# One fewer plain gate/up tile before the seven-product MLP tiles, with the T operand preparation repacked into fewer slots

A Trainium2 kernel in raw Bass, reviewed for correctness before it was run.

## The reference

~~~python
import math
import jax, jax.numpy as jnp
from jax import lax
import numpy as np
D_MODEL = 2048
BATCH = 1
SEQ = 512
DEPTH = 1
GRID_W = 64
HEAD_DIM = 128
MIX_WIDTH = D_MODEL
NA_WIDTH = MIX_WIDTH // 2
DA_WIDTH = MIX_WIDTH - NA_WIDTH
NA_HEADS = NA_WIDTH // HEAD_DIM
DA_HEADS = DA_WIDTH // HEAD_DIM
DA_QK_DIM = HEAD_DIM // 2
NA_WIN_ROWS_MAX = 8
NA_WIN_COLS = 16
T5_BUCKETS = 32
T5_MAX_DIST = 128
D_FF = -(-8 * D_MODEL // (3 * 256)) * 256
Q_BLOCK = 128
EPS = 1e-6
PROJ_WIDTH = 3 * NA_WIDTH + 2 * DA_HEADS * 2 * DA_QK_DIM + DA_WIDTH
kernel_name = "hybrid_na_diffattn_adaln_block"
def rms_norm(x, g):
    xf = x.astype(jnp.float32)
    y = xf * lax.rsqrt(jnp.mean(xf * xf, axis=-1, keepdims=True) + EPS)
    return (y * g.astype(jnp.float32)).astype(x.dtype)
def neighbourhood_attention(q, k, v, rpb):
    B, S, H, dh = q.shape
    rows = S // GRID_W
    kr = min(NA_WIN_ROWS_MAX, rows)
    kc = NA_WIN_COLS
    qg = q.reshape(B, rows, GRID_W, H, dh)
    kg = k.reshape(B, rows, GRID_W, H, dh)
    vg = v.reshape(B, rows, GRID_W, H, dh)
    r = jnp.arange(rows)
    row_start = jnp.clip(r - kr // 2, 0, rows - kr)
    key_rows = row_start[:, None] + jnp.arange(kr)[None, :]
    k_band = kg[:, key_rows]
    v_band = vg[:, key_rows]
    cidx = jnp.arange(GRID_W)
    col_start = jnp.clip(cidx - kc // 2, 0, GRID_W - kc)
    in_win = (cidx[None, :] >= col_start[:, None]) & (cidx[None, :] < col_start[:, None] + kc)
    rel_r = key_rows - r[:, None] + NA_WIN_ROWS_MAX - 1
    rel_c = jnp.clip(cidx[None, :] - cidx[:, None], -(kc - 1), kc - 1) + NA_WIN_COLS - 1
    bias = rpb.astype(jnp.float32)[:, rel_r[:, None, :, None], rel_c[None, :, None, :]]
    s = jnp.einsum('brqhd,brjkhd->bhrqjk', qg, k_band).astype(jnp.float32) * (dh ** -0.5)
    s = s + bias[None]
    s = jnp.where(in_win[:, None, :], s, -jnp.inf)
    p = jax.nn.softmax(s.reshape(B, H, rows, GRID_W, kr * GRID_W), axis=-1)
    p = p.reshape(B, H, rows, GRID_W, kr, GRID_W).astype(v.dtype)
    o = jnp.einsum('bhrqjk,brjkhd->brqhd', p, v_band)
    return o.reshape(B, S, H * dh)
def t5_bucket(rel):
    nb = T5_BUCKETS // 2
    ret = jnp.where(rel > 0, nb, 0)
    n = jnp.abs(rel)
    max_exact = nb // 2
    nf = jnp.maximum(n, 1).astype(jnp.float32)
    large = max_exact + (jnp.log(nf / max_exact) / math.log(T5_MAX_DIST / max_exact)
                         * (nb - max_exact)).astype(jnp.int32)
    large = jnp.minimum(large, nb - 1)
    return ret + jnp.where(n < max_exact, n, large)
def differential_attention(q, k, v, t5_table, lam):
    B, S, H, _, dq = q.shape
    nblk = S // Q_BLOCK
    kpos = jnp.arange(S)
    q_blocks = jnp.moveaxis(q.reshape(B, nblk, Q_BLOCK, H, 2, dq), 1, 0)
    starts = jnp.arange(nblk) * Q_BLOCK
    table = t5_table.astype(jnp.float32)
    scale = dq ** -0.5
    def block_fn(args):
        qb, start = args
        qpos = start + jnp.arange(Q_BLOCK)
        bias = jnp.transpose(table[t5_bucket(kpos[None, :] - qpos[:, None])], (2, 0, 1))
        s = jnp.einsum('bqhmd,bkhmd->bhmqk', qb, k).astype(jnp.float32) * scale
        s = s + bias[None, :, None]
        p = jax.nn.softmax(s, axis=-1)
        a = (p[:, :, 0] - lam * p[:, :, 1]).astype(v.dtype)
        return jnp.einsum('bhqk,bkhd->bqhd', a, v)
    o = lax.map(block_fn, (q_blocks, starts))
    return jnp.moveaxis(o, 0, 1).reshape(B, S, H, v.shape[-1])
def setup_inputs(seed: int = 0) -> dict:
    key = jax.random.key(seed)
    ks = jax.random.split(key, 20)
    f32 = jnp.float32
    D = D_MODEL
    nrm = lambda k, shape, s: jax.random.normal(k, shape, f32) * s
    return {
        "x": nrm(ks[0], (BATCH, SEQ, D), 1.0),
        "c": nrm(ks[1], (BATCH, D), 1.0),
        "w_ada": nrm(ks[2], (DEPTH, D, 6 * D), 0.5 * D ** -0.5),
        "b_ada": nrm(ks[3], (DEPTH, 6 * D), 0.01),
        "norm1_g": 1.0 + nrm(ks[4], (DEPTH, D), 0.02),
        "w_in": nrm(ks[5], (DEPTH, D, PROJ_WIDTH), D ** -0.5),
        "na_rpb": nrm(ks[6], (DEPTH, NA_HEADS, 2 * NA_WIN_ROWS_MAX - 1, 2 * NA_WIN_COLS - 1), 0.5),
        "na_out_g": 1.0 + nrm(ks[7], (DEPTH, NA_WIDTH), 0.02),
        "da_lambda": nrm(ks[8], (DEPTH, 4, DA_QK_DIM), 0.1),
        "da_subln_g": 1.0 + nrm(ks[9], (DEPTH, HEAD_DIM), 0.02),
        "t5_table": nrm(ks[10], (T5_BUCKETS, DA_HEADS), 0.5),
        "w_out": nrm(ks[11], (DEPTH, MIX_WIDTH, D), MIX_WIDTH ** -0.5),
        "norm2_g": 1.0 + nrm(ks[12], (DEPTH, D), 0.02),
        "w_gate": nrm(ks[13], (DEPTH, D, D_FF), D ** -0.5),
        "w_up": nrm(ks[14], (DEPTH, D, D_FF), D ** -0.5),
        "w_down": nrm(ks[15], (DEPTH, D_FF, D), D_FF ** -0.5),
        "final_g": 1.0 + nrm(ks[16], (D,), 0.02),
    }
def reference(x, c, w_ada, b_ada, norm1_g, w_in, na_rpb, na_out_g, da_lambda, da_subln_g,
              t5_table, w_out, norm2_g, w_gate, w_up, w_down, final_g):
    B, S, D = x.shape
    cs = jax.nn.silu(c)
    o1 = NA_WIDTH
    o2 = o1 + NA_WIDTH
    o3 = o2 + NA_WIDTH
    o4 = o3 + DA_HEADS * 2 * DA_QK_DIM
    o5 = o4 + DA_HEADS * 2 * DA_QK_DIM
    for layer in range(DEPTH):
        mod = cs @ w_ada[layer] + b_ada[layer]
        sh1, sc1, g1, sh2, sc2, g2 = jnp.split(mod, 6, axis=-1)
        h = rms_norm(x, norm1_g[layer]) * (1 + sc1[:, None]) + sh1[:, None]
        proj = h @ w_in[layer]
        na_q = proj[..., :o1].reshape(B, S, NA_HEADS, HEAD_DIM)
        na_k = proj[..., o1:o2].reshape(B, S, NA_HEADS, HEAD_DIM)
        na_v = proj[..., o2:o3].reshape(B, S, NA_HEADS, HEAD_DIM)
        da_q = proj[..., o3:o4].reshape(B, S, DA_HEADS, 2, DA_QK_DIM)
        da_k = proj[..., o4:o5].reshape(B, S, DA_HEADS, 2, DA_QK_DIM)
        da_v = proj[..., o5:].reshape(B, S, DA_HEADS, HEAD_DIM)
        na_o = rms_norm(neighbourhood_attention(na_q, na_k, na_v, na_rpb[layer]), na_out_g[layer])
        lam_init = 0.8 - 0.6 * math.exp(-0.3 * layer)
        lp = da_lambda[layer].astype(jnp.float32)
        lam = jnp.exp(jnp.sum(lp[0] * lp[1])) - jnp.exp(jnp.sum(lp[2] * lp[3])) + lam_init
        da_o = differential_attention(da_q, da_k, da_v, t5_table, lam)
        da_o = (rms_norm(da_o, da_subln_g[layer]) * (1.0 - lam_init)).reshape(B, S, DA_WIDTH)
        mix = jnp.concatenate([na_o, da_o], axis=-1) @ w_out[layer]
        x = x + g1[:, None] * mix
        h2 = rms_norm(x, norm2_g[layer]) * (1 + sc2[:, None]) + sh2[:, None]
        ff = (jax.nn.silu(h2 @ w_gate[layer]) * (h2 @ w_up[layer])) @ w_down[layer]
        x = x + g2[:, None] * ff
    return rms_norm(x, final_g)
_drawn_inputs = setup_inputs
def setup_inputs(seed=0):
    import zlib
    import numpy as np
    out = dict(_drawn_inputs(seed))
    spreads = {}
    factors = {'b_ada': 3.978,
     'norm1_g': 8.0,
     'na_out_g': 8.0,
     'da_lambda': 5.745,
     'da_subln_g': 8.0,
     't5_table': 2.825,
     'norm2_g': 8.0,
     'final_g': 2.906}
    for name, (base, spread) in spreads.items():
        noise = np.random.default_rng([zlib.crc32(name.encode()), seed]).standard_normal(out[name].shape)
        drawn = base * np.exp(spread * noise) if base else spread * noise
        out[name] = __import__('jax').numpy.asarray(drawn.astype(out[name].dtype))
    for name, factor in factors.items():
        out[name] = (out[name] * factor).astype(out[name].dtype)
    return out
~~~

## The kernel before

This version passed the check below.

Parts that the change does not touch are left out, as marked.

~~~python
import math
from contextlib import ExitStack
import numpy as np
import concourse.bass as bass
from concourse import mybir
from concourse.alu_op_type import AluOpType as ALU
F32 = mybir.dt.float32
F32R = mybir.dt.float32r
ACT = mybir.ActivationFunctionType
AX = mybir.AxisListType
P = 128
D = 2048
S = 512
KT = D // P
QB = S // P
NH = 16
NAH = 8
GW = 64
WIN = 16
RR, RC = 15, 31
GR = S // GW
TC = GW // QB
SUB = 8
SW = SUB * GR
NSUB = GW // SUB
NA_FROM = (5, 3, 1, 0)
NA_WIDTH = (3, 4, 4, 3)
NA_SKIP = (0, 0, 0, SW)
FF = 5632
FT = FF // P
CH = 4
FC = FT // CH
HALF = KT // 2
PW = HALF * P
DK = (6, 5)
HS = S // 2
NPL = 4
FS = FT - NPL
NF = 7
CD = 2
FD = FT // CD
EPS = 1e-6
LAM_INIT = 0.8 - 0.6 * math.exp(-0.3 * 0)
BIG = 1e30
LAG = 1
BW = 2 * (NAH - 1) * GW
RAW_A, RAW_B = 6, 4
FIRST = 2
KA, KB = 8, 5
NK = KA + KB
HEAD0 = KT + 2 * KB
WO0 = 6 * NH
assert HEAD0 + 4 * NK == 6 * NK
AO = 8
ADA = {"na4": (6, -6), "da4": (2, 48 - 2 * (NAH + 1)), "da6": (8, 56 - 8 * NK)}
ADA_O = 72
MIX_POOL = 12
MLP0 = WO0 + 2 * KT
STR0 = MLP0 + 4 * NPL
DOWN0 = STR0 + NF * FS
GRP0 = NH + KT // 2
PAD = 64
SPLIT_NO = {"A11": 0, "A22": 2, "S3": 3, "S2": 4, "S1": 5, "A12": 6, "S4": 8}
FORM_SLOT = {"A11": 0, "A22": 1, "S2": 0, "S3": 3, "S1": 4, "A12": 1, "S4": 3}
FORM_RAW = {"A11": 0, "A22": 3, "S2": 3, "S3": 0, "S1": 2, "A12": 1, "S4": 1}
def bucket_starts():
    n = np.arange(S)
    large = 8 + np.floor(2 * np.log2(np.maximum(n, 1) / 8) + 1e-9).astype(int)
    b = np.where(n < 8, n, np.minimum(large, 15))
    return [int(np.argmax(b == t)) for t in range(16)] + [S]
def layer(nc, x, c, w_ada, b_ada, norm1_g, w_first, w_in, rpb, na_g, lam_p, sub_g, t5, w_out, norm2_g, w_gu, w_down,
          final_g, out):
    ctx = ExitStack()
    with ctx:
        def sb(name, cols, dt=F32, parts=P):
            return ctx.enter_context(nc.sbuf_tensor(name, [parts, cols], dt))
        def sem(name):
            return ctx.enter_context(nc.semaphore(name))
        def bank(name):
            return ctx.enter_context(nc.psum_tensor(name, [P, S], F32))
        h_at = (nc.sbuf_base + 31) // 32 * 32
        H = sb("H", 2 * KT * S, F32R)
        H_hi, H_lo = H[:, 0:KT * S], H[:, KT * S:2 * KT * S]
        x_at = (nc.sbuf_base + 31) // 32 * 32
        X = sb("X", KT * S)
        W_hi = sb("W_hi", 2 * PW, F32R)
        W_lo = sb("W_lo", 2 * PW, F32R)
        raw_at = (nc.sbuf_base + 31) // 32 * 32
        raw = sb("raw", RAW_A * PW)
        W2_hi = nc.alloc_sbuf_tensor_at("W2_hi", [P, PW], F32R, offset=raw_at + RAW_B * PW * 4)
        W2_lo = nc.alloc_sbuf_tensor_at("W2_lo", [P, PW], F32R, offset=raw_at + (RAW_B + 1) * PW * 4)
        sq_at = (nc.sbuf_base + 31) // 32 * 32
        sq = sb("sq", 2 * S)
        sqacc = sb("sqacc", S)
        root = sb("root", S)
        rstd = sb("rstd", S)
        ones = sb("ones", P)
        ident = sb("ident", P)
        modp = sb("modp", 6 * KT * 2)
        mod = sb("mod", 6 * KT)
        st = sb("st", 8)
        bT = sb("bT", 6 * KT)
        gn1, gn2, gfin = sb("gn1", KT), sb("gn2", KT), sb("gfin", KT)
        gna, gsub = sb("gna", NAH), sb("gsub", 1)
        s1, s2 = sb("s1", KT), sb("s2", KT)
        eps, root_warm = sb("eps", 1), sb("root_warm", 1)
        lams = sb("lams", 4 * 64)
        ldot, lexp, nlam = sb("ldot", 2), sb("lexp", 2), sb("nlam", 1)
        rs, rr = sb("rs", 8), sb("rr", 8)
        nmax = sb("nmax", 8)
        LINE = 128
        sb("line_pad", (-((nc.sbuf_base + 31) // 32 * 32) % LINE) // 4 or 16)
        overlay = (nc.sbuf_base + 31) // 32 * 32
        assert overlay % LINE == 0 and x_at % LINE == 0
        att = sb("att", 8192)
        q_lo, k_lo = sb("q_lo", S, F32R), sb("k_lo", S, F32R)
        adar = sb("adar", 2 * 1024)
        csb = sb("csb", D)
        TW = HALF * HS
        def form_pair(name, at):
            both = nc.alloc_sbuf_tensor_at(name, [P, 2 * TW], F32R, offset=at)
            return both[:, 0:TW], both[:, TW:2 * TW], nc.alloc_sbuf_tensor_at(name + "_f", [P, TW], F32, offset=at + 4 * TW)
        def hi_lo(hi, lo):
            return bass.AP(hi.tensor, hi.offset, [hi.ap[0], [lo.offset - hi.offset, 2], hi.ap[1]])
        assert sq_at == raw_at + RAW_B * PW * 4 + 4 * TW
        T1, T2, T3 = [form_pair(f"T{i + 1}", overlay + 8 * i * TW) for i in range(3)]
        T4 = form_pair("T4", raw_at + RAW_B * PW * 4)
        tail = nc.alloc_sbuf_tensor_at("tail", [P, 4 * HS], F32, offset=overlay + 24 * TW)
        Ea, Eb = tail[:, 0:S], tail[:, S:2 * S]
        p1s, u2, u3 = tail[:, 0:S], tail[:, 0:HS], tail[:, S:S + HS]
        H_f = nc.alloc_sbuf_tensor_at("H_f", [P, KT * S], F32, offset=h_at + KT * S * 4)
        gf = sb("gf", 2 * S)
        gate, ftile = gf[:, 0:S], gf[:, S:2 * S]
        gate_a, gate_b = gate[:, 0:HS], gate[:, HS:S]
        E0 = [att[:, S * q:S * q + S] for q in range(4)]
        E1 = [att[:, S * (4 + q):S * (5 + q)] for q in range(2)]
        split_att = nc.alloc_sbuf_tensor_at("split_att", [P, 7 * S], F32R, offset=overlay + 6 * S * 4)
        PT = [[split_att[:, S * (2 * i + w):S * (2 * i + w + 1)] for w in range(2)] for i in range(2)]
        q_hi, k_hi, V_hi = [split_att[:, S * i:S * (i + 1)] for i in (4, 5, 6)]
        vT = att[:, 13 * S:14 * S]
        V_low = nc.alloc_sbuf_tensor_at("V_low", [P, S], F32R, offset=x_at + (KT - 1) * S * 4)
        V_lo = V_low[:, :]
        bias = att[:, 14 * S:14 * S + BW]
        na_rows = bias[:, 0:4 * SW].rearrange("p (r e) -> p r e", r=GR)
        na_mid, na_left, na_right = [bias[:, at * SW:(at + n) * SW] for at, n in ((4, 4), (8, 3), (11, 3))]
        PN_hi, PN_lo = split_att[:, 0:2 * S], split_att[:, 2 * S:4 * S]
        first = [att[:, 1024 * s:1024 * s + 1024] for s in range(8)]
        mod_rows = [att[:, 2048 * s:2048 * s + 2048] for s in range(4)]
        sq1 = [sq[:, 0:S], sq[:, S:2 * S], gate, ftile]
        key_stage = [adar[:, S * s:S * s + S] for s in range(4)]
        key_land = raw[:, RAW_B * PW:RAW_B * PW + S]
        rpb_d = nc.dram_tensor("rpb_d", [2 * PAD + NAH * RR * RC], F32, kind="Internal")
        t5_d = nc.dram_tensor("t5_d", [NAH, 1024], F32, kind="Internal")
        f_d = nc.dram_tensor("f_d", [FT, P, S], F32, kind="Internal")
        keys_d = nc.dram_tensor("keys_d", [NK, P, S], F32, kind="Internal")
        PS = ctx.enter_context(nc.psum_tensor("PS", [P, 2 * S], F32))
        Pb = [bank("P0"), PS[:, 0:S]]
# ... lines 158 to 245 left out
        F_RUNS = ((0, 4), (4, 8), (8, 12), (12, 16), (16, 20), (20, 24), (24, 28),
# ... lines 247 to 260 left out
        SUM_PE = (5, 7, 9, 11, 13, 15)
        SUM_DVE = tuple(k for k in range(KT) if k not in SUM_PE)
        KEY_SLOTS = (0, 1, 4, 5)
        LATE_SLOTS = (2, 3, 0, 1)
# ... lines 265 to 273 left out
        PAIR_SRC = (0, 2, 1, 3)
# ... lines 275 to 809 left out
        def _(act):
# ... lines 811 to 975 left out
                    act.wait_ge(used, k - 1)
                r0 = KEY_SLOTS[k % 4] * PW
                act.activation(w_parts(k % 2)[0], raw[:, r0:r0 + PW], ACT.Copy).then_inc(hi_done, 1)
                act.wait_ge(xn_made, k + 1)
                act.activation(H_hi[:, k * S:k * S + S], X[:, k * S:k * S + S], ACT.Copy).then_inc(h_hi, 1)
            def split_late(i):
                split(KT + i, i % 2, LATE_SLOTS[i % 4], 16 * (i // 4 + 1))
            def take_early_key(e):
                act.wait_ge(used, KT if e < KA else KT + 2 * (e - KA) + 2)
                if e >= 4:
                    act.wait_ge(key_stored[e % 4], 16 * (e // 4))
                bank = key_banks[e] if e < KA else Pb[(e - KA + 1) % 2]
                act.activation(*key_views("na" if e < NAH else "da", key_stage[e % 4], bank[:, :]), ACT.Copy).then_inc(key_out, 1)
            def shift_high(k):
                act.activation(H_hi[:, k * S:k * S + S], X[:, k * S:k * S + S], ACT.Identity, bias=mod[:, k:k + 1])\
                    .then_inc(shift_hi, 1)
            split_late(0)
            take_early_key(0)
            split_late(1)
            take_early_key(1)
            take_early_key(2)
            take_early_key(3)
            split_late(2)
            take_early_key(4)
            take_early_key(5)
            split_late(3)
            take_early_key(6)
            take_early_key(7)
            for j in range(KB - 1):
                if j:
                    split_late(2 * j + 2)
                    split_late(2 * j + 3)
                take_early_key(KA + j)
            act.wait_ge(lam_dot, 2)
            act.activation(lexp[:, :], ldot[:, :], ACT.Exp).then_inc(lam_exp, 1)
            split_head(0, 0, 4)
            act.wait_ge(shift_ready, 1)
            for k in range(HALF):
                shift_high(k)
            split_head(0, 1, 4)
            take_early_key(NK - 1)
            for k in range(HALF, KT):
                shift_high(k)
            split_head(0, 2, 4)
            split_head(0, 3, 4)
            take_q(0, 4, "na")
            take_key(0)
            split_head(1, 0, 4)
            take_v4(0, "na")
            na_step4(1, "na", 0)
            with act.Fori(2, NAH) as p:
                na_step4(p, "na", p - 1)
            na_step4(NAH, "da", NAH - 1)
            da_step4(NAH + 1, NAH, False)
            with act.Fori(NAH + 2, NK - 1) as p:
                da_step4(p, p - 1, True)
            da_step4(NK - 1, NK - 2, True, 6)
            da_step6(NK, NK - 1, prev=True)
            with act.Fori(NK + 1, NH - 1) as p:
                da_step6(p, p - 1)
            da_step6(NH - 1, NH - 2, na_sum=True)
            last = NH - 1
            def split_out(i, j, slot=None, slot_free=2):
                if j == 4:
                    i, j = i + 1, 0
                split(4 * i + (WO0 + j), j % 2 if slot is None else slot, j, landings(j, i + NH),
                      slot_free=slot_free)
            exp(last, "da", 0)
            mix_high(8)
            mix_high(9)
            exp(last, "da", 1)
            split_out(0, 2, 1, 3)
            mix_high(10)
            mix_high(11)
            exp(last, "da", 2)
            mix_high(12)
            mix_high(13)
            exp(last, "da", 3)
            act.wait_ge(o_out, NH - 1)
            mix_high(14)
            take_v_high(last)
            for k in range(QB):
                take_turned(last, k)
                if k == 1:
                    split_out(0, 3, 2, 2)
            split_out(0, 4, slot_free=4)
            o_square(last)
            o_rooted(last)
            act.wait_ge(o_out, NH)
            mix_high(KT - 1)
            with act.Fori(1, KT // 2) as i:
                for j in range(1, 5):
                    split_out(i, j)
            split_out(KT // 2, 1, 2, 0)
            col_root(3)
            for k in range(KT):
                act.wait_ge(t_made, k + 1)
                act.activation(H_hi[:, k * S:k * S + S], E0[k % 4], ACT.Identity, bias=mod[:, 3 * KT + k:3 * KT + k + 1])\
                    .then_inc(h2_hi, 1)
                if k == HALF + 1:
                    split_out(KT // 2, 3, 2)
            def split_gu(f, j, slot_free=2):
                split(MLP0 + 4 * f + j, j % 2, j, landings(j, f + GRP0), slot_free=slot_free)
            def t_high_half(u):
                for i, t in enumerate((T1, T3, T2, T4)):
                    act.wait_ge(t_step, 6 * u + 3 + i)
                    act.activation(t[0][:, u * HS:u * HS + HS], t[2][:, u * HS:u * HS + HS], ACT.Copy).then_inc(t_hi, 1)
            def split_form(f, a, what, value, free):
                act.wait_ge(what, value)
                act.wait_ge(used, free)
                act.activation(form_parts(FORM_SLOT[a])[0], raw_form(FORM_RAW[a]), ACT.Copy).then_inc(hi_done, 1)
            def split_loaded(f, a, free):
                slot = FORM_RAW[a]
                split_form(f, a, raw_in[slot], landings(slot, f + GRP0), free)
            split_gu(1, 0, 4)
            act.wait_ge(used, MLP0 + 3)
            act.activation(gate, Pb[0][:, :], ACT.Silu).then_inc(gated, 1)
            for f in range(1, NPL):
                for j in range(1, 4):
                    split_gu(f, j)
                    if 3 * f - 4 + j < HALF:
                        t_high_half(3 * f - 4 + j)
                act.wait_ge(used, MLP0 + 4 * f + 2)
                act.wait_ge(f_made, f)
                act.activation(gate, Pb[0][:, :], ACT.Silu).then_inc(gated, 1)
                if f < NPL - 1:
                    split_gu(f + 1, 0)
                else:
                    split_loaded(NPL, "A11", STR0 - 1)
            split_loaded(NPL, "A22", STR0)
            def keep_p1(f, first):
                act.wait_ge(used, form_no(f, 1))
                if not first:
                    act.wait_ge(c12_made, 2 * f - (2 * NPL + 1))
                act.activation(p1s, Pb[0][:, 0:S], ACT.Copy).then_inc(p1_kept, 1)
            def keep_11(f):
                act.wait_ge(used, form_no(f, 6))
                act.wait_ge(f_made, f)
                act.activation(gate_a, Pb[0][:, HS:S], ACT.Copy).then_inc(b_kept, 1)
            def silu(f):
                act.wait_ge(c11_made, nth(f))
                act.wait_ge(c12_made, 2 * f - (2 * NPL - 2))
                act.activation(gate, gate, ACT.Silu).then_inc(silu_made, 1)
            def product_set(f, first=False, last=False):
                split_form(f, "S3", summed, 4 * f + (1 - 4 * NPL), form_no(f, 0))
                split_form(f, "S2", summed, 4 * f + (3 - 4 * NPL), form_no(f, 1))
                split_form(f, "S1", summed, 4 * f + (2 - 4 * NPL), form_no(f, 0))
                keep_p1(f, first)
                split_loaded(f, "A12", form_no(f, 2))
                if not first:
                    silu(f - 1)
                if last:
                    split_down(0, 0, 0, slot_free=5)
                else:
                    split_loaded(f + 1, "A11", form_no(f, 3))
                split_form(f, "S4", summed, 4 * f + (4 - 4 * NPL), form_no(f, 4))
                keep_11(f)
                if not last:
                    split_loaded(f + 1, "A22", form_no(f, 6))
            product_set(NPL, True)
            with act.Fori(NPL + 1, FT - 1) as f:
                product_set(f)
            def f_high(*ts):
                for t in ts:
                    f_landed(act, t)
                    hi, _, full = f_home(t)
                    act.activation(hi, full, ACT.Copy).then_inc(f_hi, 1)
            def split_down(c, i, q, by_row=False, slot_free=2):
                if isinstance(q, int) and q == 8:
                    c, i, q = (c, i + 1, 0) if not isinstance(i, int) or i < HALF - 1 else (c + 1, 0, 0)
                split(down_no(c, i, q), q % 2, q % 4, 16 * (2 * i + (8 * 2 * c + FT + GRP0 + q // 4)) + landings(q % 4, 0),
                      down_cols(q, by_row), slot_free)
            product_set(FT - 1, last=True)
            f_high(0, 1)
            split_down(0, 0, 1, slot_free=3)
            f_high(2, 3, 4, 5)
            silu(FT - 1)
            f_high(6, 7)
            for q, ts in ((2, (8, 9, 10)), (3, (11, 12, 13)), (4, (14, 15, 16)), (5, (17, 18, 19)), (6, (20, 21)), (7, ()),
                          (8, ())):
                split_down(0, 0, q)
                f_high(*ts)
            for q in range(1, 9):
                split_down(0, 1, q)
                if q <= 28 - FD:
                    f_high(FD + q - 1)
            def down_pair(c, i, by_row=False, end=9):
                for q in range(1, end):
                    split_down(c, i, q, by_row)
            with act.Fori(2, HALF - 1) as i:
                down_pair(0, i)
            down_pair(0, HALF - 1)
            for q, ts in ((1, range(28, 34)), (2, ()), (3, range(34, 39)), (4, ()), (5, range(39, 44)), (6, ()), (7, ()),
                          (8, ())):
                split_down(1, 0, q)
                f_high(*ts)
            with act.Fori(1, HALF - 1) as i:
                down_pair(1, i)
            down_pair(1, HALF - 1, True, 8)
            col_root(4)
        @block.vector
        def _(dve):
            def split(n, slot, raw_slot, cols=PW):
                dve.wait_ge(hi_done, n + 1)
                hi, lo = w_parts(slot)
                dve.tensor_tensor(lo[:, 0:cols], raw[:, raw_slot * PW:raw_slot * PW + cols], hi[:, 0:cols].bitcast(F32),
                                  ALU.subtract).then_inc(lo_done, 1)
            def split_head(p, w, each):
                split(piece_no(p, w, each), w % 2, w)
            def dot(wt, acc, count_sem):
                half = acc % 2
                dve.tensor_tensor_reduce(wt, wt, csb[:, half * 1024:half * 1024 + 1024], 1.0, 0.0, ALU.mult, ALU.add,
                                         st[:, acc:acc + 1]).then_inc(count_sem, 1)
            def ada(p, form, v):
                u, _ = ada_of(p, form)
                if v == 0:
                    dve.wait_ge(kept, p)
                dve.wait_ge(ada_in[v % 2], 8 * u + 16 * (v // 2 + 1))
                dot(adar[:, (v % 2) * 1024:(v % 2) * 1024 + 1024], v, ada_dot)
            def bias_scores(a, kind, q):
                maps = 1 if kind == "na" else 2
                if q == 0:
                    if kind == "na":
                        dve.wait_ge(bias_step, 10 * a + 10)
                    else:
                        dve.wait_ge(bias_in, 16 * a - 16 * (NAH - 1))
                    if not isinstance(a, int) or a > 0:
                        dve.wait_ge(turned, 4 * a)
                if kind == "da" and q >= 2:
                    dve.wait_ge(probs, 4 * a + (q - 1))
                for m in range(maps):
                    t = q * maps + m
                    wait_before(dve, dve_passed, scored, score_no(a, kind) + (t + 1))
                    if kind == "na":
                        e = na_scores(q)
                        table = (na_right, na_mid, na_mid, na_left)[q]
                        dve.tensor_tensor_reduce(e, score_bank(kind, q, m)[:, 0:NA_WIDTH[q] * SW], table, 1.0, 3e38, ALU.add, ALU.min,
                                                 nmax[:, t:t + 1]).then_inc(biased, 1)
                        continue
                    e = E0[q] if m == 0 else E1[q % 2]
                    b0 = P * (QB - 1 - q)
                    dve.tensor_tensor_reduce(e, score_bank(kind, q, m)[:, :], bias[:, b0:b0 + S], 1.0, 3e38, ALU.add, ALU.min,
# ... lines 1218 to 1527 left out
            turned_low(last, 1)
            split(WO0 + 3, 2, 3)
            mix_low(14)
            turned_low(last, 2)
            turned_low(last, 3)
            dve.wait_ge(kept, heads_kept)
            add_mod(2 * KT, 3 * KT, 0)
            split(WO0 + 4, 0, 0)
            take_o(last, "da")
            mix_low(KT - 1)
            def update_x(m, bank, g0, n_used):
                dve.wait_ge(used, n_used)
                xm = X[:, bass.ds(m * S, S)]
                dve.scalar_tensor_tensor(xm, bank[:, :], mod[:, bass.ds(m + g0, 1)], xm, ALU.mult, ALU.add)\
                    .then_inc(x_new, 1)
            dve.wait_ge(xb_in[0], 16)
            update_x(0, Pb[1], 2 * KT, WO0 + 3)
            update_x(1, Pb[0], 2 * KT, WO0 + 4)
            def out_pair(i):
                def ada_out(v):
                    dve.wait_ge(first_in[v], 16 * i)
                    dot(first[v], v, first_dot)
                n = 4 * i + WO0
                final = isinstance(i, int) and i > 1
                split(n + 1, 1, 1)
                dve.wait_ge(kept, i + (heads_kept - 1))
                ada_out(0)
                ada_out(1)
                if final:
                    ada_out(2)
                split(n + 2, 0, 2)
                if isinstance(i, int) and i == 1:
                    for g in range(1, 4):
                        dve.wait_ge(xb_in[g], 16)
                update_x(2 * i, Tb[0], 2 * KT, n + 2)
                if final:
                    ada_out(3)
                    ada_out(4)
                    split(n + 3, 1, 3)
                    ada_out(5)
                    ada_out(6)
                    ada_out(7)
                    split(n + 4, 0, 0)
                else:
                    ada_out(2)
                    split(n + 3, 1, 3)
                    ada_out(3)
                    ada_out(4)
                    ada_out(5)
                    split(n + 4, 0, 0)
                    ada_out(6)
                    ada_out(7)
                dve.wait_ge(first_dot, AO * i)
                dve.tensor_copy(modp[:, bass.ds(AO * i + (64 + ADA_O - AO), AO)], st[:, 0:AO]).then_inc(kept, 1)
                if final:
                    split(MLP0 + 1, 2, 1)
                    dve.wait_ge(kept, heads_kept + KT // 2 - 1)
                    add_mod(3 * KT, 6 * KT, 2)
                    dve.scalar_tensor_tensor(s2[:, :], mod[:, 4 * KT:5 * KT], 1.0, gn2[:, :], ALU.add, ALU.mult)\
                        .then_inc(mod_ready, 1)
                    dve.wait_ge(mod_ready, 5)
                update_x(2 * i + 1, Tb[1], 2 * KT, n + 4)
            out_pair(1)
            with dve.Fori(2, KT // 2 - 1) as i:
                out_pair(i)
            out_pair(KT // 2 - 1)
            col_rstd(3)
            def scaled(k):
                if k >= 4:
                    dve.wait_ge(mlp_ready, k - 3)
                dve.scalar_tensor_tensor(E0[k % 4], X[:, k * S:k * S + S], s2[:, k:k + 1], Mb[:, :],
                                         ALU.mult, ALU.mult).then_inc(t_made, 1)
            def h2_low(k):
                dve.wait_ge(h2_hi, k + 1)
                dve.scalar_tensor_tensor(H_lo[:, k * S:k * S + S], E0[k % 4], mod[:, 3 * KT + k:3 * KT + k + 1],
                                         H_hi[:, k * S:k * S + S].bitcast(F32), ALU.add, ALU.subtract)\
                    .then_inc(mlp_ready, 1)
            scaled(0)
            scaled(1)
            for k in range(KT):
                if k + 2 < KT:
                    scaled(k + 2)
                h2_low(k)
                if k == HALF + 1:
                    split(MLP0 + 3, 2, 3)
            def split_gu(f, j):
                split(MLP0 + 4 * f + j, j % 2, j)
            def make_t(u):
                s0 = 6 * u
                half = slice(u * HS, u * HS + HS)
                for i, (dst, k) in enumerate(((Ea, u), (Eb, u + HALF))):
                    at = slice(k * S, k * S + S)
                    dve.tensor_tensor(dst, H_hi[:, at].bitcast(F32), H_lo[:, at].bitcast(F32), ALU.add).then_inc(t_step, 1)
                b11, b12, b21, b22 = Ea[:, 0:HS], Ea[:, HS:S], Eb[:, 0:HS], Eb[:, HS:S]
                dve.wait_ge(t_step, s0 + 1)
                dve.tensor_tensor(T1[2][:, half], b11, b12, ALU.subtract).then_inc(t_step, 1)
                dve.wait_ge(t_step, s0 + 2)
                dve.tensor_tensor(T3[2][:, half], b22, b12, ALU.subtract).then_inc(t_step, 1)
                dve.wait_ge(t_step, s0 + 3)
                dve.tensor_tensor(T2[2][:, half], b22, T1[2][:, half], ALU.add).then_inc(t_step, 1)
                dve.wait_ge(t_step, s0 + 5)
                dve.tensor_tensor(T4[2][:, half], T2[2][:, half], b21, ALU.subtract).then_inc(t_step, 1)
            def t_low(u):
                half = slice(u * HS, u * HS + HS)
                for i, (hi, lo, full) in enumerate((T1, T3, T2, T4)):
                    dve.wait_ge(t_hi, 4 * u + i + 1)
                    dve.tensor_tensor(lo[:, half], full[:, half], hi[:, half].bitcast(F32), ALU.subtract).then_inc(t_lo, 1)
            def split_form(f, a):
                dve.wait_ge(hi_done, split_no(f, a))
                hi, lo = form_parts(FORM_SLOT[a])
                dve.tensor_tensor(lo, raw_form(FORM_RAW[a]), hi.bitcast(F32), ALU.subtract).then_inc(lo_done, 1)
            def add_raw(dst, a, b):
                dve.tensor_tensor(raw_part(dst), raw_part(a), raw_part(b), ALU.add).then_inc(summed, 1)
            split_gu(1, 0)
            dve.wait_ge(gated, 1)
            dve.wait_ge(used, MLP0 + 4)
            dve.tensor_tensor(ftile, gate, Pb[1][:, :], ALU.mult).then_inc(f_made, 1)
            for f in range(1, NPL):
                for j in range(1, 4):
                    split_gu(f, j)
                    u = 3 * f - 4 + j
                    if u < HALF:
                        make_t(u)
                    if 0 < u <= HALF:
                        t_low(u - 1)
                split_gu(f + 1, 0) if f < NPL - 1 else split_form(NPL, "A11")
                dve.wait_ge(gated, f + 1)
                dve.wait_ge(used, MLP0 + 4 * f + 4)
                dve.wait_ge(f_stored, 16 * f)
                dve.tensor_tensor(ftile, gate, Pb[1][:, :], ALU.mult).then_inc(f_made, 1)
            def halves(ap):
                return ap.rearrange("p (w c) -> p w c", w=2)
            def u_2(f):
                dve.wait_ge(used, form_no(f, 3))
                dve.wait_ge(p1_kept, nth(f))
                dve.tensor_tensor(p1s, Tb[0][:, 0:S], p1s, ALU.subtract).then_inc(u_made, 1)
            def u_2_fold(f):
                dve.wait_ge(u_made, 4 * f - (4 * NPL - 1))
                dve.tensor_tensor(u2, p1s[:, 0:HS], p1s[:, HS:S], ALU.add).then_inc(u_made, 1)
            def u_3a(f):
                dve.wait_ge(used, form_no(f, 4))
                dve.wait_ge(u_made, 4 * f - (4 * NPL - 2))
                dve.tensor_tensor(u3, u2, Sb[1][:, 0:HS], ALU.subtract).then_inc(u_made, 1)
            def u_3b(f):
                dve.wait_ge(u_made, 4 * f - (4 * NPL - 3))
                dve.tensor_tensor(u3, u3, Sb[1][:, HS:S], ALU.subtract).then_inc(u_made, 1)
            def c_2(f):
                up, part = halves(ftile), PS[:, :].rearrange("p (w h c) -> p w h c", w=2, h=2)
                dve.wait_ge(used, form_no(f, 5))
                dve.wait_ge(u_made, 4 * f - (4 * NPL - 4))
                dve.wait_ge(f_stored, 16 * f)
                dve.tensor_tensor(up, u3.unsqueeze(1).broadcast_to([P, 2, HS]), part[:, :, 0, :], ALU.subtract)\
                    .then_inc(c2_made, 1)
                dve.wait_ge(c2_made, 2 * f - (2 * NPL - 1))
                dve.tensor_tensor(up, up, part[:, :, 1, :], ALU.subtract).then_inc(c2_made, 1)
            def c_11(f):
                dve.wait_ge(b_kept, nth(f))
                dve.tensor_tensor(gate_a, gate_a, Pb[0][:, 0:HS], ALU.add).then_inc(c11_made, 1)
            def c_12a(f):
                dve.wait_ge(used, form_no(f, 7))
                dve.wait_ge(u_made, 4 * f - (4 * NPL - 4))
                dve.tensor_tensor(gate_b, Sb[0][:, 0:HS], u2, ALU.subtract).then_inc(c12_made, 1)
            def c_12b(f):
                dve.wait_ge(c12_made, 2 * f - (2 * NPL - 1))
                dve.tensor_tensor(gate_b, gate_b, Sb[0][:, HS:S], ALU.add).then_inc(c12_made, 1)
            def f_product(f):
                dve.wait_ge(silu_made, nth(f))
                dve.wait_ge(c2_made, 2 * f - (2 * NPL - 2))
                dve.tensor_tensor(ftile, ftile, gate, ALU.mult).then_inc(f_made, 1)
            def sum_3(f):
                dve.wait_ge(raw_in[2], landings(2, f + GRP0))
                add_raw(0, 0, 2)
            def sum_1(f):
                dve.wait_ge(raw_in[3], landings(3, f + GRP0))
                add_raw(2, 2, 3)
            def sum_2(f):
                dve.wait_ge(summed, 4 * f - (4 * NPL - 2))
                add_raw(3, 3, 0)
            def sum_4(f):
                dve.wait_ge(summed, 4 * f - (4 * NPL - 3))
                add_raw(1, 1, 3)
            def product_set(f, first=False, last=False):
                split_form(f, "S3")
                if not first:
                    c_12a(f - 1)
                split_form(f, "S2")
                split_form(f, "S1")
                if not first:
                    c_12b(f - 1)
                split_form(f, "A12")
                u_2(f)
                if not first:
                    f_product(f - 1)
                u_2_fold(f)
                sum_4(f)
                u_3a(f)
                if last:
                    split(DOWN0 - 1, 0, 0, down_cols(0, False))
                else:
                    split_form(f + 1, "A11")
                u_3b(f)
                split_form(f, "S4")
                c_2(f)
                if not last:
                    sum_3(f + 1)
                c_11(f)
                if not last:
                    sum_1(f + 1)
                    split_form(f + 1, "A22")
                    sum_2(f + 1)
            sum_3(NPL)
            sum_1(NPL)
            split_form(NPL, "A22")
            sum_2(NPL)
            product_set(NPL, True)
            with dve.Fori(NPL + 1, FT - 1) as f:
                product_set(f)
            def f_low(*ts):
                for t in ts:
                    dve.wait_ge(f_hi, t + 1)
                    hi, lo, full = f_home(t)
                    dve.tensor_tensor(lo, full, hi.bitcast(F32), ALU.subtract).then_inc(f_ready, 1)
            def split_down(c, i, q, by_row=False):
                if q == 8:
                    c, i, q = (c, i + 1, 0) if not isinstance(i, int) or i < HALF - 1 else (c + 1, 0, 0)
                split(down_no(c, i, q), q % 2, q % 4, down_cols(q, by_row))
            def add_down(c, i, b, banks, by_row=False):
                update_x(2 * i + b, banks[b], 5 * KT, down_no(c, i, 4 * b + 4 if by_row else 7 + b))
            product_set(FT - 1, last=True)
            f_low(0, 1)
            split_down(0, 0, 1)
            f_low(2, 3, 4, 5)
            c_12a(FT - 1)
            c_12b(FT - 1)
            f_low(6, 7)
            f_product(FT - 1)
            for q, ts in ((2, (8, 9, 10)), (3, (11, 12, 13)), (4, (14, 15, 16)), (5, (17, 18, 19)), (6, (20, 21)), (7, ()),
                          (8, ())):
                split_down(0, 0, q)
                f_low(*ts)
            for b in range(2):
                add_down(0, 0, b, (Ob, Mb))
            for q in range(1, 9):
                split_down(0, 1, q)
                if q <= 28 - FD:
# ... lines 1773 to 1919 left out
def kernel(x, c, w_ada, b_ada, norm1_g, w_in, na_rpb, na_out_g, da_lambda, da_subln_g, t5_table, w_out, norm2_g,
# ... lines 1921 to 1950 left out
    for name, a in arrays.items():
        a = np.ascontiguousarray(a)
        ins["in_" + name] = a
        args.append(nc.dram_tensor("in_" + name, a.shape, mybir.dt.from_np(a.dtype), kind="ExternalInput").ap())
    args.append(nc.dram_tensor("out_0", (P, KT * S), F32, kind="ExternalOutput").ap())
# ... lines 1956 to 1960 left out
~~~

## The change

The MLP computes its first NPL feed-forward tiles with ordinary products and the rest with a seven-product Strassen–Winograd scheme. While the plain tiles run, the Vector and Scalar engines prepare the T1..T4 operands. The change lowers NPL from 4 to 3, so one more tile takes seven products instead of eight. The eight T column blocks must then fit in six split slots instead of nine, so a table `T_AT` puts two blocks in two of the slots. The last low part is made just before the first Strassen split.

~~~diff
--- before.py
+++ after.py
@@ -33,9 +33,10 @@
 HALF = KT // 2
 PW = HALF * P
 DK = (6, 5)
 HS = S // 2
-NPL = 4
+NPL = 3
+T_AT = ((0,), (1, 2), (3, 4), (5,), (6,), (7,))
 FS = FT - NPL
 NF = 7
 CD = 2
 FD = FT // CD
@@ -1092,10 +1093,10 @@
             act.activation(gate, Pb[0][:, :], ACT.Silu).then_inc(gated, 1)
             for f in range(1, NPL):
                 for j in range(1, 4):
                     split_gu(f, j)
-                    if 3 * f - 4 + j < HALF:
-                        t_high_half(3 * f - 4 + j)
+                    for u in T_AT[3 * f - 4 + j]:
+                        t_high_half(u)
                 act.wait_ge(used, MLP0 + 4 * f + 2)
                 act.wait_ge(f_made, f)
                 act.activation(gate, Pb[0][:, :], ACT.Silu).then_inc(gated, 1)
                 if f < NPL - 1:
@@ -1644,13 +1645,14 @@
             dve.tensor_tensor(ftile, gate, Pb[1][:, :], ALU.mult).then_inc(f_made, 1)
             for f in range(1, NPL):
                 for j in range(1, 4):
                     split_gu(f, j)
-                    u = 3 * f - 4 + j
-                    if u < HALF:
+                    for u in T_AT[3 * f - 4 + j]:
                         make_t(u)
-                    if 0 < u <= HALF:
-                        t_low(u - 1)
+                        if u > 0:
+                            t_low(u - 1)
+                if f == NPL - 1:
+                    t_low(HALF - 1)
                 split_gu(f + 1, 0) if f < NPL - 1 else split_form(NPL, "A11")
                 dve.wait_ge(gated, f + 1)
                 dve.wait_ge(used, MLP0 + 4 * f + 4)
                 dve.wait_ge(f_stored, 16 * f)
~~~

## The check

The check is the build for the chip, then a run in the instruction-level simulator with its race detector on. The run must end, and the outputs must be finite and agree with the reference within bounds. The ways it can end:

A. it passes
B. a data race: two accesses to the same memory (SBUF, PSUM or DRAM) that nothing orders, a PSUM bank conflict among them
C. a semaphore race: a wait that different increments can meet, or an increment or clear that is not ordered with a wait and can change what the wait sees
D. deadlock or hang: instructions wait on each other for ever, whether the build finds the cycle, the simulator stops, or the run times out
E. NaN or inf turns up in an output or on the way
F. wrong values: finite, but they differ from the reference by more than the check allows
G. a read of memory that was never written or still holds another tile's data, or an access out of bounds
H. the build refuses the kernel: no space, an operand or instruction that the hardware rules do not allow, or a check of the builder such as low-precision accumulation
I. the chip stops the program with an error

## The review, before the run

**Coverage of the table.** With NPL = 3, f is 1..2 and j is 1..3, so `3 * f - 4 + j` runs 0..5. `T_AT` has six entries and names 0..7 once each, in order. Both engines index it alike. DVE calls `t_low(u - 1)` after each `make_t(u)`, giving low parts 0..6, and `t_low(HALF - 1)` at f = 2 gives 7. The totals are t_step 48, t_hi 32 and t_lo 32, as before.

**Ea/Eb reuse (least trusted).** Previously a `split_gu` stood between consecutive `make_t` calls. Its hi_done wait came after ACT had seen `t_step` 6u+6, so T4(u) was known to be complete. Now `make_t(1), t_low(0), make_t(2)` run with no such wait.
- T1, T2 and T3 of u=1 are covered, because T4 waits `t_step, s0 + 5`.
- T4(1) reads `b21` in Eb, and `make_t(2)` overwrites Eb. This is a write after a read on one in-order engine.
- The passing version already relies on that order. `sum_3(NPL)` reads raw part 2, and `sum_1(NPL)` overwrites it with only a `raw_in[3]` wait between. `sum_2` likewise overwrites raw part 3 after the A22 split read it.
- Every read after write inside `make_t` keeps its own wait.

**T full and low parts share storage.** `t_low(u)` overwrites the full value ACT reads. Each write waits `t_hi, 4 * u + i + 1`, which follows ACT's read. For the new tail `t_low(7)`:
- T2's read of T1 is done, because T4(7) waited for step 47.
- T4's read of T2 precedes the overwrite on the same engine.
- The read of T4's own full value is ordered through t_step 48 and t_hi 32.

**Deadlock.** The ACT order is split(1,2), high 1, high 2, split(1,3), high 3, high 4, silu, split(2,0). The DVE order is split(1,2), make 1, low 0, make 2, low 1, split(1,3), make 3, low 2, make 4, low 3, split(2,0).
- low 1 needs t_hi 8, which needs only t_step 12 from make 1.
- high 2 needs t_step 18, which needs only low 0 ahead of it.
- At the end low 7 needs high 7, which needs t_step 48, already issued.
- ACT's silu for f=2 needs `used` 138 and `f_made` 2. Neither depends on low 7 or on the A11 split. No cycle.

**Overlays.** T4's high half lies on W2, last read by plain tile 0. DVE waits `used, MLP0 + 4` before the first `make_t`, and ACT inherits that through t_step. The tail becomes p1s/u3 only after ACT has seen t_step 48. The sums start after all `make_t` calls in DVE order. Making T blocks earlier only adds reads of H, which is fixed by then.

**Counts.** STR0 is 140 and DOWN0 is 140 + 7·41 = 427.
- ACT's Strassen splits raise hi_done to 141 (A11), 142 (A22), then 143..149. That matches `SPLIT_NO` steady state.
- The last set's replacement split is number DOWN0 − 1, waiting for 427 = 140 + 7·41.
- The summed, u_made, c2_made and c12_made offsets are written in NPL and start at their first counts for f = 3.
- f_made and f_stored use absolute tile numbers.
- DOWN0 changes parity, but the visible down splits choose their slot by `q % 2`, not by piece number.

**Host layout and signs.** The sums only add. T1 is `b11 - b12`, and `u_2`, `u_3a` and `c_2` subtract, so the raw up weights enter with their natural sign. Moving tile 3 from plain to Strassen therefore needs no negated weights. `landings(slot, f + GRP0)` is uniform across both forms.

**Numerics.** One more of 44 tiles uses an arithmetic that already passes for 40.

**Residual doubt.** The tensor and DMA blocks and helpers such as `form_no` and `split_no` are out of sight. A literal 4 there would break counts, but the visible formulas carry NPL throughout.

Chances: A 87%, B 4%, C 2%, D 3%, E 0.5%, F 2%, G 0.5%, H 1%, I 0%.
Forecast: A.

## The result

The version failed with a data race.

~~~text
RaceCondition: Single-core race (core 0)
WRITE(tail_59) without proper synchronization with prior op READ(tail_59) which is DVE instruction #1118, but this WRITE is only synchronized with DVE instructions through #1117.
Prior Instruction I-9050 : DVE TensorTensor wait:S[t_step]>=11 out=[dt.float32@T4_f_58_set+256:[[2048, 128], [1, 256]]] in=[dt.float32@T2_f_54_set+256:[[2048, 128], [1, 256]], dt.float32@tail_59_set+512:[[1024, 128], [1, 256]]] op=AluOpType.subtract  update:S[t_step]++1
Current Instruction I-9060 : DVE TensorTensor out=[dt.float32@tail_59_set+512:[[1024, 128], [1, 512]]] in=[dt.float32@H_set+5120:[[16384, 128], [1, 512]], dt.float32@H_set+13312:[[16384, 128], [1, 512]]] op=AluOpType.add  update:S[t_step]++1
~~~

## The repair

A later version passed the same check. Against the failing version:

~~~diff
--- before.py
+++ after.py
@@ -1609,18 +1609,20 @@
                 if k + 2 < KT:
                     scaled(k + 2)
                 h2_low(k)
                 if k == HALF + 1:
                     split(MLP0 + 3, 2, 3)
             def split_gu(f, j):
                 split(MLP0 + 4 * f + j, j % 2, j)
             def make_t(u):
                 s0 = 6 * u
+                if u:
+                    dve.wait_ge(t_step, s0)
                 half = slice(u * HS, u * HS + HS)
                 for i, (dst, k) in enumerate(((Ea, u), (Eb, u + HALF))):
                     at = slice(k * S, k * S + S)
                     dve.tensor_tensor(dst, H_hi[:, at].bitcast(F32), H_lo[:, at].bitcast(F32), ALU.add).then_inc(t_step, 1)
                 b11, b12, b21, b22 = Ea[:, 0:HS], Ea[:, HS:S], Eb[:, 0:HS], Eb[:, HS:S]
                 dve.wait_ge(t_step, s0 + 1)
                 dve.tensor_tensor(T1[2][:, half], b11, b12, ALU.subtract).then_inc(t_step, 1)
                 dve.wait_ge(t_step, s0 + 2)
                 dve.tensor_tensor(T3[2][:, half], b22, b12, ALU.subtract).then_inc(t_step, 1)
~~~

## Why

**The fault.** `T_AT` puts two blocks in one split slot. Index 1 is f = 1, j = 2 (3 − 4 + 2 = 1), and its entry is `(1, 2)`. The Vector engine there runs `split_gu(1, 2)`, `make_t(1)`, `t_low(0)`, `make_t(2)`, `t_low(1)`. No `split_gu` stands between the two `make_t` calls.

**Decoding the message.** The prior read waits `t_step>=11`. That is `s0 + 5` with s0 = 6, so it is the T4 step of u = 1. It writes T4 at +256, which is u·HS for u = 1. It reads `tail` at +512, 256 wide, which is `b21 = Eb[:, 0:HS]`. The current write covers `tail` +512, 512 wide, which is all of `Eb`. Its inputs start at H+5120 = 10·512 and H+13312 = 8192 + 5120. So k = 10 = u + HALF, and this is the Eb step of `make_t(2)`.

**What orders the write.** Six steps per u raise `t_step`: Ea, Eb, T1, T3, T2, T4. For u = 1 these are counts 7 to 12.
- The T4 instruction's own wait proves count 11, which is T2(1). In code order that is the instruction just before T4(1), hence "through #1117".
- `t_low(0)` waits `t_hi` 1 to 4. The Scalar engine gives those after `t_step` 3 to 6.
- The `hi_done` wait of `split_gu(1, 2)` likewise reaches only `t_high_half(0)`, so count 6.
- `make_t(2)` issues its Ea and Eb writes with no wait of their own.

Nothing the Vector engine has waited for by then carries count 12, so the read by T4(1) (#1118) is unordered with the Eb write. The Ea write is not reported because its readers, T1(1) and T3(1), are counts 9 and 10, below 11.

**Why the earlier version passed.** There a `split_gu` stood between consecutive `make_t` calls. On the Scalar engine, the matching split follows `t_high_half(u)`, whose last wait is `t_step` 6u + 6. The Vector engine's `hi_done` wait therefore carried T4(u)'s completion by way of the other engine. Packing two blocks into one slot removed that hidden ordering.

**A second instance.** Index 2, `(3, 4)`, has the same hole. T4(3) is count 24. `make_t(4)` knows at most 23 from T4(3)'s own wait, and `t_low(2)` reaches only 18. The tool reported the first pair only, so this one was not run as a separate case.

**The repair.** The lines `if u:` and `dve.wait_ge(t_step, s0)` make `make_t(2)` wait for 12, the increment of T4(1), and `make_t(4)` wait for 24. In the printed code only the six steps of `make_t` raise `t_step`, so 6u is reached only when every step of u − 1 is complete. This is real ordering on completion, not a silenced check. It cannot deadlock, since the awaited increments come from instructions earlier in the same queue. For u = 3, 5, 6 and 7, and for u = 1, an intervening split already carries the ordering. The repair's diff contains nothing else, and `NPL`, `T_AT` and the late `t_low(HALF - 1)` stay as they were.

**Not settled.** The printed lines show no wait that covers the A22 split's read of raw part 3 before `sum_2`'s write of it (`sum_2` waits only for the count of `sum_1`, which was issued before that split), yet the check accepts that. The helpers `raw_form` and `raw_part` are left out. There the read and the write appear to cover the same elements, while here a 256-wide read meets a 512-wide write. Whether that is the checker's reason is not shown.

## On a chip

Harm on a chip is not shown, and it looks unlikely. The Trainium skill's page "VectorE: DVE Perf Modes" measures stale data between Vector instructions only for a read after a write, where one intervening Vector instruction already cured them; here the four instructions of `t_low(0)` and the Ea write stand between the read and the Eb write. No page measures a Vector write after an earlier Vector instruction's read, so this is an inference.

## The review in hindsight

The review found the exact pair, called it least trusted, and then chose A. The step that went wrong is "This is a write after a read on one in-order engine." It assumed that the race detector counts issue order on one engine as ordering for a write after a read.

The support was an analogy: "The passing version already relies on that order", from `sum_3`, `sum_1` and `sum_2`. Those use `raw_part` and `raw_form`, whose definitions are left out, and accesses that look the same in shape. Nothing printed showed that their acceptance extends to a 256-wide read under a 512-wide write, and here the check refused it.

The printed code also held evidence the other way. From k = 4 on, `scaled(k)` waits `mlp_ready, k - 3` before it overwrites `E0[k % 4]`. That count is `h2_low(k - 4)` on the same engine, and `h2_low` had already waited for the Scalar engine's read through `h2_hi`. As far as the printed lines show, what the wait adds is the order of a Vector write after a Vector read.

The review had also noted that the old `split_gu` gave T4(u)'s completion. Counting the highest `t_step` observed before the Eb write gives 11 against a needed 12. The coverage, deadlock and overlay checks were consistent with the repaired run passing.

## What to carry to other kernels

When work is repacked so that two trips run back to back, list every wait that used to stand between them and ask what it carried by way of another engine. For each reused scratch buffer, take the highest semaphore count the writer has observed and compare it with the count of each reader. Do this even when reader and writer share one engine, because this check can refuse a write after a read that only issue order protects. A passing neighbour of similar form is not proof; check whether its access shapes and hidden waits match.
